# A change to a kernel

A Trainium2 kernel in raw Bass. Each change is traced through the code before it is run; then its result is given, and at the end why.

## The inputs

From the reference program:

~~~python
D_MODEL = 1024
BATCH = 1
SEQ = 1024
DEPTH = 1
D_MIX = D_MODEL
D_A = D_MIX // 2
D_B = D_MIX - D_A
CHUNK = 128
H_A = 4
HD_A = D_A // H_A
H_B = 4
HD_B = D_B // H_B
CONV_W = 31
D_FF = 4 * D_MODEL
IN_COLS = 2 * D_A + 2 * D_B
EPS = 1e-6
DEPTH_2 = 2
N_A_LAYERS = DEPTH_2 // 2
N_B_LAYERS = DEPTH_2 - N_A_LAYERS
QB = 128
DA_HEAD_DIM = 64
DA_HEADS = D_MODEL // (2 * DA_HEAD_DIM)
DA_QK = DA_HEADS * 2 * DA_HEAD_DIM
DA_V = DA_HEADS * 2 * DA_HEAD_DIM
DA_IN = 2 * DA_QK + DA_V + DA_V
LAMBDA_INIT = tuple(0.8 - 0.6 * math.exp(-0.3 * l) for l in range(N_A_LAYERS))
SB_HEAD_DIM = 64
SB_HEADS = D_MODEL // SB_HEAD_DIM
SB_W = SB_HEADS * SB_HEAD_DIM
SB_IN = SB_W + SB_W
ROPE_THETA = 500000.0
ROT_DIM = DA_HEAD_DIM // 4
RMS_EPS = 1e-6
_drawn_inputs = setup_inputs
def setup_inputs(seed=0):
    out = dict(first_inputs(seed))
    for name, value in second_inputs(seed + 1).items():
        if name != "x":
            out[name + "_2"] = value
    return out
def setup_inputs(seed=0):
    import zlib
    import numpy as np
    out = dict(_drawn_inputs(seed))
    spreads = {}
    factors = {'sgu_ln_g': 3.856,
     'sgu_ln_b': 8.0,
     'conv_ln_b': 4.939,
     'a_norm_2': 4.021,
     'a_q_norm_2': 8.0,
     'a_k_norm_2': 8.0,
     'a_lq1_2': 7.542,
     'a_lk1_2': 5.4,
     'a_lk2_2': 4.772,
     'a_subln_2': 6.245,
     'kv_norm_2': 7.005,
     'b_norm_2': 7.102}
    for name, (base, spread) in spreads.items():
        noise = np.random.default_rng([zlib.crc32(name.encode()), seed]).standard_normal(out[name].shape)
        drawn = base * np.exp(spread * noise) if base else spread * noise
        out[name] = __import__('jax').numpy.asarray(drawn.astype(out[name].dtype))
    for name, factor in factors.items():
        out[name] = (out[name] * factor).astype(out[name].dtype)
    return out
~~~

## The kernel

This version passes the check below. Parts that the changes do not touch are left out, as marked.

~~~python
import math
from contextlib import ExitStack
import concourse.bass as bass
from concourse import mybir
F32 = mybir.dt.float32
F16 = mybir.dt.float16
BF16 = mybir.dt.bfloat16
I32 = mybir.dt.int32
ALU = mybir.AluOpType
ACT = mybir.ActivationFunctionType
AX = mybir.AxisListType
P = 128
S = 1024
D = 1024
NT = S // P
# ... lines 16 to 20 left out
TINY = 1.0e-30
EXPONENT = 0x7F800000
# ... lines 23 to 31 left out
    def up(self, *key, by=1):
        self.n += by
        self.value[key] = self.n
        return self.sem, by
    def at(self, *key):
        return self.sem, self.value.get(key, 1)
    def last(self):
        return self.sem, self.n
class Nothing:
    def then_inc(self, sem, by):
        return self
# ... lines 43 to 45 left out
    def wait_ge(self, sem, value):
        if sem and self.passed.get(sem.name, 0) < value:
            self.passed[sem.name] = value
            if self.engine:
                self.engine.wait_ge(sem, value)
    def matmul(self, *a, **k):
        return self.engine.matmul(*a, **k) if self.engine else Nothing()
    def transpose(self, *a):
        return self.engine.transpose(*a) if self.engine else Nothing()
    def dma_start(self, *a):
        return self.engine.dma_start(*a) if self.engine else Nothing()
    def activation(self, *a, **k):
        return self.engine.activation(*a, **k) if self.engine else Nothing()
# ... lines 59 to 66 left out
    def tensor_scalar(self, *a):
        return self.engine.tensor_scalar(*a) if self.engine else Nothing()
# ... lines 69 to 76 left out
    def tensor_reduce(self, *a, **k):
        return self.engine.tensor_reduce(*a, **k) if self.engine else Nothing()
    def reciprocal(self, *a):
        return self.engine.reciprocal(*a) if self.engine else Nothing()
# ... lines 81 to 89 left out
        self.turn, self.place, self.held, self.before, self.emptied = 0, {}, {}, {}, {}
# ... lines 91 to 97 left out
    def take_at(self, key, i):
        self.place[key], self.before[key] = i, self.held.get(i)
        self.held[i] = key
        return self.aps[i]
# ... lines 102 to 104 left out
        up = signal.up(*mark)
        for key in keys:
            self.emptied[key] = signal.last()
        return up
    def free(self, key):
        return self.emptied.get(self.before[key], (None, 0))
# ... lines 111 to 138 left out
def block_kernel(nc, A):
    ctx = ExitStack()
    with ctx:
# ... lines 142 to 144 left out
        def sig(name):
            if name not in signals:
                signals[name] = Signal(ctx.enter_context(nc.semaphore("s_" + name)))
            return signals[name]
# ... lines 149 to 152 left out
        RG = sb("RG", [P, 16384])
# ... lines 154 to 172 left out
        lamt = sb("lamt", [P, 8])
        st = sb("st", [P, 64])
        rs = sb("rs", [P, 64])
        dg = sb("dg", [P, 4, P])
# ... lines 177 to 182 left out
        epst = sb("epst", [P, 1])
        PS = ctx.enter_context(nc.psum_tensor("PS", [P, 4096], F32))
        banks = Banks(PS)
# ... lines 186 to 190 left out
        def col(i, n=1):
            return scl[:, i:i + n]
        def w_col(i, j):
            return col(72 + 3 * (i % 4) + j)
        def w_inv(i):
            return col(48 + i % 3)
# ... lines 197 to 200 left out
        def w_slot(i):
            s = tile_slot(i)
            return RG[:, 4096 * s + 4096:4096 * s + 8192].bitcast(F16)
        def w_wide(i):
            return TILES[i][1] is None
        def w_half(i, s):
            return w_slot(i)[:, 4096 * s:4096 * s + 4096].rearrange("p (k n) -> p k n", k=4 if w_wide(i) else 8)
        def w_raw(i):
            return RG[:, 12288:16384] if i == 1 else RG[:, 0:4096]
        def w_source(i):
            name, c, rows = TILES[i]
            w = A[name][0] if len(A[name].shape) == 3 else A[name]
            w = w[rows:rows + 512, :] if c is None else w[:, c:c + 512]
            return w.rearrange("(k p) n -> p k n", p=P)
        last_product = {}
# ... lines 216 to 220 left out
        def h_rhs(k, n, s):
            return HT[:, 4 * n:4 * n + 4, s, k, :]
# ... lines 223 to 242 left out
        X0 = R2[:, :].rearrange("p (t d) -> p t d", t=NT)
        XS = R3[:, 4096:8192].rearrange("p (t d) -> p t d", t=4)
# ... lines 245 to 248 left out
        V = R3[:, 0:4096].rearrange("p (t d) -> p t d", t=8)
# ... lines 250 to 276 left out
        GG = R0[:, :].rearrange("p (t d) -> p t d", t=8)
        EA = [WS[:, 1024 * i:1024 * i + 1024] for i in range(4)]
        E2 = [WS[:, 4096 + 1024 * i:5120 + 1024 * i] for i in range(3)]
        AT = [OV[:, 0:1024], WS[:, 7168:8192]]
# ... lines 281 to 284 left out
        EB = [WS[:, 1024 * i:1024 * i + 1024] for i in range(4)]
# ... lines 286 to 337 left out
            return halves(len(hs) * width(i))
        def width(i):
            return 128 * (i + 1)
        def down_order(c, n):
            return [("down", c, mi, n) for mi in range(8)]
        ff_middle = {c: down_order(c - 2, 0) + down_order(c - 2, 1) for c in range(2, 8)}
# ... lines 344 to 357 stand in the diff
                        mm = e.matmul(b, w_half(i, ws)[:, k, 128 * m:128 * m + 128], rhs(k, n, hs),
                                      start=(k == 0 and ws + hs == 0), stop=(k == last and ws == 1))
                mm.then_inc(*full.up(*key))
                last_product[i] = key
            def product_n(i, t, key, ready=None):
                b = banks.take(key)
                e.wait_ge(*sig("weight").at(i))
                e.wait_ge(*banks.free(key))
                for k in range(8):
                    if ready:
                        e.wait_ge(*ready(k))
                    for hs, ws in ((0, 0), (0, 1), (1, 0)):
                        mm = e.matmul(b, h_lhs(k, t, hs), w_half(i, ws)[:, k, :],
                                      start=(k == 0 and ws + hs == 0), stop=(k == 7 and hs == 1))
                mm.then_inc(*full.up(*key))
                last_product[i] = key
            def bound(i):
                b = banks.take(("bound", i))
                e.wait_ge(*sig("w_peak").at(i))
                e.wait_ge(*banks.free(("bound", i)))
                e.matmul(b[:, 0:1], ones[:, :], w_col(i, 0), start=True, stop=True).then_inc(*full.up("bound", i))
# ... lines 379 to 381 left out
            def h_ready(name, n):
                if name == "norm1":
                    return lambda k: sig("bank_dve").at("ht", n, k)
                return lambda k: sig("h_low").at(name, n, k)
            def sums(name, n):
                b = banks.take(("sums", name, n))
                e.wait_ge(*sig("square_sum").at(name, n, 7))
                e.wait_ge(*banks.free(("sums", name, n)))
                for j in range(2 if name == "final" else 1):
                    for t in range(4):
                        mm = e.matmul(b[:, 4 * j + t:4 * j + t + 1], squares_at(name, n, 0, j)[:, 128 * t:128 * t + 128],
                                      ones[:, 0:1], start=True, stop=True)
                mm.then_inc(*full.up("sums", name, n))
            def spread(*key):
                b = banks.take(("spread",) + key)
                e.wait_ge(*sig("diagonal").at(*key))
                e.wait_ge(*banks.free(("spread",) + key))
                e.matmul(b, ones[:, :], dg[:, :, :].rearrange("p t q -> p (t q)"),
                         start=True, stop=True).then_inc(*full.up("spread", *key))
            def tokens(name, n, X, places, ks=range(8)):
                for k in ks:
                    b = banks.take_at((name, n, k), places[k])
                    e.wait_ge(*banks.free((name, n, k)))
# ... lines 405 to 432 stand in the diff
                    e.wait_ge(*banks.free(("taps",)))
                    e.transpose(b[:, 0:124], taps_t, ident[0:124, 0:124]).then_inc(*full.up("taps"))
                product_t(0, m, 1, h_rhs, ("val", m, 1), places[m][1], ready=h_ready("norm1", 1))
                product_t(1, m, 1, h_rhs, ("gate", m, 1), places[m][2])
            for c in range(3):
                b = banks.take_at(("line", c), (4, 5, 1)[c])
                e.wait_ge(*sig("constants").at("ones"))
                e.wait_ge(*banks.free(("line", c)))
                e.matmul(b, ones[0:1, :], line_t[:, 512 * c:512 * c + 512],
                         start=True, stop=True).then_inc(*full.up("line", c))
            b = banks.take_at(("sgut",), 6)
            e.wait_ge(*sig("constants").at("sgu_w"))
            e.wait_ge(*banks.free(("sgut",)))
            for h in range(4):
                mm = e.transpose(b[:, 128 * h:128 * h + 128], sguw_t[:, h, :], ident[:, :])
            mm.then_inc(*full.up("sgut"))
            tokens_raw(0)
            for t in range(NT):
                product_n(2, t, ("v", t))
            for mi, n in tile_first:
                product_t(3, mi, n, h_rhs, ("u", mi, n))
            banks.among = range(6)
            for h in range(4):
                for n in range(2):
                    b = banks.take(("sgu", h, n))
                    e.wait_ge(*sig("constants").at("sgu_b"))
                    e.wait_ge(*banks.free(("sgu", h, n)))
# ... lines 460 to 462 left out
                    for c in range(4):
                        t = 4 * n + c
                        e.wait_ge(*sig("v_norm").at(t))
                        mm = e.matmul(b[:, 128 * c:128 * c + 128], V[:, t, 128 * h:128 * h + 128], sguK[:, h, :],
# ... lines 467 to 488 left out
            def centre_sums(mi):
                b = banks.take(("csum", mi))
                e.wait_ge(*banks.free(("csum", mi)))
                for n in range(2):
                    e.wait_ge(*sig("bank_act").at("cent", mi, n))
                    for t in range(4):
                        mm = e.matmul(b[:, 4 * n + t:4 * n + t + 1],
# ... lines 496 to 506 left out
            def out_part(part, n, c, mi, ks=range(4)):
# ... lines 508 to 515 left out
                for k in ks:
# ... lines 517 to 520 left out
                    for ws, hs in ((0, 0), (0, 1), (1, 0)):
                        mm = e.matmul(b, w_half(i, ws)[:, 4 * part + k, 128 * mi:128 * mi + 128],
# ... lines 523 to 560 left out
            def up(c):
                for z, (mi, n) in enumerate(half_first):
                    if c == 0 and z == 1:
                        sums("norm2", 1)
                    if c == 0 and z == 2:
                        spread("norm2", 1)
                    product_t(UP[c], mi, n, h_rhs, ("up", c, mi, n), ready=h_ready("norm2", n))
# ... lines 568 to 585 left out
            def qk_turn(u):
# ... lines 587 to 589 left out
                for h in range(4):
                    mm = e.transpose(b[:, 128 * h:128 * h + 128], qkb(u)[:, 128 * h:128 * h + 128], ident[:, :])
# ... lines 592 to 644 left out
            def turn_a(v, part):
                if 0 <= v < N and part < len(halves(da_width(v))):
# ... lines 647 to 650 left out
                    for x in range(0, n, 128):
                        mm = e.transpose(b[:, x:x + 128], EA[v % 4][:, at + x:at + x + 128], ident[:, :])
                    mm.then_inc(*full.up("ta", v, s))
            N = len(da_groups)
            for u in range(N + 3):
# ... lines 656 to 658 left out
                if u >= 3:
                    v = u - 3
                    i, hs = da_groups[v]
                    for x, h in enumerate(hs):
# ... lines 663 to 667 left out
                        for j in range(i + 1):
                            at = width(i) * x + 128 * j
                            e.wait_ge(*sig("turned_a").at(v, at // 512))
                            mm = e.matmul(bo[:, 128 * (h % 4):128 * (h % 4) + 128], AT[v % 2][:, at:at + 128],
# ... lines 672 to 707 left out
            def gate_turn(i):
                for g in range(2):
# ... lines 710 to 712 left out
                    for k in range(4):
                        at = 512 * g + 128 * k
                        mm = e.transpose(b[:, 128 * k:128 * k + 128], GG[:, i, at:at + 128], ident[:, :])
# ... lines 716 to 718 left out
            def scores(groups):
# ... lines 720 to 728 left out
                for two in range(0, len(items), 2):
# ... lines 730 to 738 left out
                    for u, i, h, z in pair:
                        mm = e.matmul(z[:, w - 128:w], identb[:, :], maskb[:, :], start=False, stop=True,
                                      skip_group_check=True)
                        if two + 2 >= len(items) or len(groups) == 2:
                            if u != groups[0] or len(groups) == 1 or len(pair) == 2:
                                last = mm
# ... lines 745 to 751 left out
            for u in range(N + 2):
# ... lines 753 to 757 left out
                for part in range(2):
                    if 1 <= u < N + 1 and part < len(sb_halves(u - 1)):
# ... lines 760 to 764 left out
                        for x in range(0, n, 128):
                            mm = e.transpose(b[:, x:x + 128], EB[v % 4][:, at + x:at + x + 128], ident[:, :])
                        mm.then_inc(*full.up("tb", v, s))
                    if u >= 2:
# ... lines 769 to 772 left out
                        for x, h, j in blocks[mid:] if part else blocks[:mid]:
# ... lines 774 to 780 left out
                            mm = e.matmul(banks.ap(("pvb", i, g))[:, 64 * (h % 8):64 * (h % 8) + 64],
# ... lines 782 to 787 left out
            for c in range(2):
                for t in range(NT):
# ... lines 790 to 795 left out
                    e.wait_ge(*banks.free(("xr", t, c)))
                    for k in range(4):
                        mm = e.transpose(b[:, 128 * k:128 * k + 128], XB3[:, 4 * c + k, 128 * t:128 * t + 128],
                                         ident[:, :])
                    mm.then_inc(*full.up("xr", t, c))
        def vector(e):
            full, step = sig("bank_full"), sig("dve_step")
            def measure(i):
                e.wait_ge(*sig("raw1" if i == 1 else "raw").at(i))
                e.tensor_reduce(w_col(i, 0), w_raw(i), AX.X, ALU.max,
                                apply_absolute_value=True).then_inc(*sig("w_peak").up(i))
            def power(inv, f, top, bits=14, key=None):
                done = sig("bank_dve") if key else step
                up = banks.empty([key], done, *key) if key else step.up()
                e.tensor_scalar(inv, top, TINY, 2.0 ** -bits, ALU.max, ALU.mult).then_inc(*up)
                e.wait_ge(*done.last())
                e.tensor_scalar(inv.bitcast(I32), inv.bitcast(I32), EXPONENT, None,
                                ALU.bitwise_and).then_inc(*step.up())
                e.wait_ge(*step.last())
                return e.reciprocal(f, inv)
            def low_half(high, low, src, f):
                return e.scalar_tensor_tensor(low, src, f, high, ALU.mult, ALU.subtract)
            def factor(i):
                if i in BOUNDED:
                    key = ("bound", i)
                    e.wait_ge(*full.at(*key))
                    power(w_inv(i), w_col(i, 2), banks.ap(key)[:, 0:1], key=key).then_inc(*sig("w_factor").up(i))
                    return
                e.wait_ge(*sig("w_top").at(i))
                power(w_inv(i), w_col(i, 2), w_col(i, 1)).then_inc(*sig("w_factor").up(i))
# ... lines 826 to 836 stand in the diff
                low_half(s[:, 0:4096], s[:, 4096:8192], w_raw(i), w_col(i, 2)).then_inc(*sig("weight").up(i))
            def feed(i, use):
                if (i, use) in LOW:
                    convert_low(LOW[i, use])
                if (i, use) in MEASURE:
                    measure(MEASURE[i, use])
                if (i, use) in CONVERT:
                    factor(CONVERT[i, use])
            def scale(i, inv, j=0):
                e.wait_ge(*sig("weight").at(i))
                e.tensor_tensor(w_scale(i, j), w_inv(i), inv, ALU.mult).then_inc(*sig("w_scale").up(i, j))
            def h_scale(i, norm):
                at = NORM[norm]
                scale(i, HINV[:, at:at + 1])
            def inverse(name, n):
                e.wait_ge(*sig("root").at(name, n))
                e.reciprocal(rs[:, 4 * n:4 * n + 4], st[:, 4 * n:4 * n + 4]).then_inc(*step.up())
            def diagonal(before, key, r):
                e.wait_ge(*step.last())
                if before:
                    e.wait_ge(*full.at("spread", *before))
                e.tensor_tensor(dg[:, :, :], ident[:, :].rearrange("p (o q) -> p o q", o=1).broadcast_to([P, 4, P]),
                                rs[:, r:r + 4].rearrange("p (t o) -> p t o", o=1).broadcast_to([P, 4, P]),
                                ALU.mult).then_inc(*sig("diagonal").up(*key))
            def normalize(name, n, X, raw, ks=range(8)):
                e.wait_ge(*full.at("spread", name, n))
                b = banks.ap(("spread", name, n))
                for k in ks:
# ... lines 865 to 867 left out
                    e.scalar_tensor_tensor(raw(k), X[:, k, cols512(n)], gain(name, k), b, ALU.mult, ALU.mult).then_inc(*up)
                    if k:
                        normalize_low(name, n, raw, k - 1)
                if k == 7:
                    normalize_low(name, n, raw, 7)
            def normalize_low(name, n, raw, k):
                e.wait_ge(*sig("h_high").at(name, n, k))
                e.tensor_tensor(HT[:, 4 * n:4 * n + 4, 1, k, :], tokens4(raw(k)), HT[:, 4 * n:4 * n + 4, 0, k, :],
                                ALU.subtract).then_inc(*sig("h_low").up(name, n, k))
            def residual(X, k, n, key, i, j=0):
                e.wait_ge(*full.at(*key))
                e.wait_ge(*sig("w_scale").at(i, j))
                x = X[:, k, cols512(n)]
# ... lines 881 to 886 left out
            e.memset(ones[:, :], 1.0).then_inc(*sig("constants").up("ones"))
            e.memset(epst[:, :], EPS).then_inc(*sig("constants").up("eps"))
            e.memset(identb[:, :], 1.0)
            e.wait_ge(*full.at("cols"))
            e.tensor_copy(cols[:, :], banks.ap(("cols",))[:, 0:60]).then_inc(
                *banks.empty([("cols",)], sig("bank_dve"), "cols"))
            e.wait_ge(*sig("bank_dve").last())
            e.tensor_reduce(scl[:, 6:12], cols[:, 0:48].rearrange("p (g k) -> p g k", g=6), AX.X, ALU.max,
# ... lines 895 to 900 stand in the diff
            for a, z in ((0, 2), (3, 6)):
# ... lines 902 to 949 stand in the diff
                for m, w in taps_order[taken[0]:taken[0] + k]:
                    first = turned_taps if m == 3 else 0
                    if w == first + 1:
                        e.wait_ge(*sig("glu").at(m, 1))
                        e.tensor_scalar(MIX[:, 4 + m, :], G[:, m, first:first + S], tap(first, m), gain("conv_b", m),
# ... lines 955 to 960 left out
            def glu(m, n):
                e.wait_ge(*sig("w_scale").at(0, 0))
                e.wait_ge(*sig("bank_act").at("gate", m, n))
                e.wait_ge(*full.at("val", m, n))
                e.scalar_tensor_tensor(G[:, m, PAD + 512 * n:PAD + 512 * n + 512], banks.ap(("val", m, n)), w_scale(0),
                                       sgt[n], ALU.mult, ALU.mult).then_inc(
                    *banks.empty([("val", m, n)], sig("glu"), m, n))
            e.wait_ge(*full.at("ht", 1, 7))
            e.memset(G[:, :, 0:PAD], 0.0).then_inc(*sig("constants").up("pad"))
            e.wait_ge(*sig("small_in").at("all"))
            for j in range(3):
                e.tensor_copy(bias_part, bias).then_inc(*step.up())
                e.wait_ge(*step.last())
# ... lines 974 to 980 left out
                e.wait_ge(*step.last())
            e.tensor_copy(maskb[:, :], mq_t).then_inc(*sig("constants").up("mask_q"))
            e.tensor_tensor(sguw_t, sguw_t, tril_t.rearrange("p (o s) -> p o s", o=1).broadcast_to([P, 4, P]),
                            ALU.mult).then_inc(*sig("constants").up("sgu_w"))
            e.wait_ge(*sig("gain_top").at("conv"))
            e.tensor_scalar(col(28), col(26), math.sqrt(P - 1.0), None, ALU.mult).then_inc(*step.up())
            e.wait_ge(*step.last())
# ... lines 988 to 993 stand in the diff
                    e.wait_ge(*full.at("taps"))
                    e.tensor_copy(taps, banks.ap(("taps",))[:, 0:124]).then_inc(
                        *banks.empty([("taps",)], sig("bank_dve"), "taps"))
                    e.wait_ge(*sig("bank_dve").last())
                if m == 2:
                    run_taps(1)
                    convert_low(2)
                    h_scale(2, "norm1")
                if m:
                    run_taps(3 if m == 2 else 7)
                if m == 1:
                    factor(2)
# ... lines 1006 to 1013 left out
            e.tensor_copy(sguK, banks.ap(("sgut",)).rearrange("p (h t) -> p h t", h=4)).then_inc(
                *banks.empty([("sgut",)], sig("constants"), "sgu_b"))
# ... lines 1016 to 1018 left out
            e.tensor_scalar(subln, LB0[:, 384:512], 1.0 - LAM0, None, ALU.mult).then_inc(*sig("constants").up("subln"))
            e.tensor_tensor_reduce(LB0[:, 128:192], LB0[:, 128:192], LB0[:, 192:256], 1.0, 0.0, ALU.mult, ALU.add,
                                   lamt[:, 0:1])
            e.tensor_tensor_reduce(LB0[:, 256:320], LB0[:, 256:320], LB0[:, 320:384], 1.0, 0.0, ALU.mult, ALU.add,
                                   lamt[:, 1:2]).then_inc(*sig("lambda_sums").up())
# ... lines 1024 to 1034 left out
                e.tensor_tensor(ssc, scl[:, 6:7], scl[:, 7:8], ALU.mult).then_inc(*sig("constants").up("ssc"))
# ... lines 1036 to 1076 left out
            e.tensor_copy(identb[:, :], ident[:, :]).then_inc(*sig("constants").up("identity"))
# ... lines 1078 to 1178 left out
            def up(c):
                for z in range(8):
                    if c == 0 and z == 1:
                        inverse("norm2", 1)
                        diagonal(("norm2", 0), ("norm2", 1), 4)
                    if c == 0 and z in (2, 3):
                        normalize("norm2", 1, XT, lambda k: SQ2n[:, k, :], range(4 * z - 8, 4 * z - 4))
                    feed(UP[c], z + 1)
                    if z == 0:
                        h_scale(UP[c], "norm2")
                    for y in range(z + 1) if c == 0 and z == 3 else [z] if c or z > 3 else []:
                        ff_square(c, y)
                e.wait_ge(*sig("ff_square").last())
                e.tensor_reduce(col(112 + c % 2), col(96 + 8 * (c % 2), 8), AX.X,
                                ALU.max).then_inc(*sig("ff_peak").up(c))
# ... lines 1194 to 1407 left out
                    e.tensor_reduce(w_col(31, 0), col(112, 4), AX.X, ALU.max).then_inc(*sig("w_peak").up(31))
# ... lines 1409 to 1476 left out
            e.tensor_copy(maskb[:, :], OV[:, 2048:2176]).then_inc(*sig("constants").up("mask_s"))
# ... lines 1478 to 1488 left out
            for u in range(N + 3):
# ... lines 1490 to 1518 left out
                if u >= 3 and sb_groups[u - 3][1][-1] == 15:
                    i = sb_groups[u - 3][0]
                    e.wait_ge(*sig("g_gated").at(i, 1))
                    e.tensor_reduce(col(24 + i), GG[:, i, :], AX.X, ALU.max,
                                    apply_absolute_value=True).then_inc(*sig("g_peak").up(i))
# ... lines 1524 to 1543 left out
        def scalar(e):
# ... lines 1545 to 1560 left out
            def square(name, n, k, X, ready):
                e.wait_ge(*ready)
                for j in range(2 if name == "final" else 1):
# ... lines 1564 to 1566 left out
                    e.activation(squares_at(name, n, k, j), X[:, k, cols512(n)], ACT.Square, scale=scale_).then_inc(
                        *sig("square").up(name, n, k, j))
            def root(name, n):
                e.wait_ge(*full.at("sums", name, n))
                e.wait_ge(*sig("constants").at("eps"))
                e.activation(st[:, 4 * n:4 * n + 4], banks.ap(("sums", name, n))[:, 0:4], ACT.Sqrt, bias=epst[:, 0:1],
                             scale=1.0 / D).then_inc(*banks.empty([("sums", name, n)], sig("root"), name, n))
            def normalize(name, n, raw, ks=range(8), ready=None):
                if ready:
                    e.wait_ge(*ready)
                for k in ks:
                    e.wait_ge(*sig("h_raw").at(name, n, k))
                    e.copy(HT[:, 4 * n:4 * n + 4, 0, k, :], tokens4(raw(k))).then_inc(*sig("h_high").up(name, n, k))
            def bank_high_act(key):
                e.wait_ge(*full.at(*key))
                e.activation(bank_high(key), banks.ap(key), ACT.Copy, scale=2.0 ** -20).then_inc(
                    *sig("bank_high").up(*key))
            def total(i):
                e.wait_ge(*sig("raw1" if i == 1 else "raw").at(i))
                if i == 2:
                    e.wait_ge(*sig("weight").at(1))
                if 3 <= i < 7:
                    e.wait_ge(*full.at(*last_product.get(i - 3, ())))
                out = R3[:, 0:2048].bitcast(F16) if i == 7 else w_slot(i)[:, 0:4096]
                if i == 7:
# ... lines 1592 to 1597 stand in the diff
                    *sig("rows_in").up("all" if name == "conv_ln_b" else name, by=16))
            def tokens_root(n):
                for t in range(4 * n, 4 * n + 4):
                    e.wait_ge(*sig(f"x_in{t}").at())
                    if n and t == 4:
                        e.wait_ge(*full.at("ht", 0, 7))
                    e.activation(XS[:, t % 4, :], X0[:, t, :], ACT.Square, accum_out=mx[:, t:t + 1]).then_inc(
                        *sig("x_square").up(t))
                e.wait_ge(*sig("constants").at("eps"))
                e.wait_ge(*sig("x_square").at(4 * n + 3))
                e.activation(st[:, 4 * n:4 * n + 4], mx[:, 4 * n:4 * n + 4], ACT.Sqrt, bias=epst[:, 0:1],
                             scale=1.0 / D).then_inc(*sig("x_root").up(n))
            def tokens_high(n, ks=range(8)):
                for k in ks:
                    key = ("ht", n, k)
                    e.wait_ge(*full.at(*key))
                    e.wait_ge(*sig("gains").at(0))
                    e.activation(HT[:, 4 * n:4 * n + 4, 0, k, :], tokens4(banks.ap(key)), ACT.Copy,
                                 scale=gain("norm1", k)).then_inc(*sig("ht_high").up(n, k))
            def tokens_raw(n):
                for k in range(0, 8, 2 if n else 1):
# ... lines 1619 to 1639 stand in the diff
                e.wait_ge(*sig("w_scale").at(1, 0))
                if m:
                    e.wait_ge(*sig("glu").at(m - 1, n))
                e.activation(sgt[n], banks.ap(("gate", m, n)), ACT.Sigmoid, scale=w_scale(1)).then_inc(
                    *banks.empty([("gate", m, n)], sig("bank_act"), "gate", m, n))
            for m in range(4):
# ... lines 1646 to 1651 left out
            tokens_raw(0)
            total(3)
            e.wait_ge(*sig("lambda_sums").at())
            e.activation(lamt[:, 2:4], lamt[:, 0:2], ACT.Exp).then_inc(*sig("lambda_exp").up())
            for t in range(NT):
                e.wait_ge(*full.at("v", t))
                e.wait_ge(*sig("w_scale").at(2, 0))
                if t == 0:
                    e.wait_ge(*sig("lambda_sums").at())
                    e.wait_ge(*sig("constants").at("sgu_b"))
                e.activation(V[:, t, :], banks.ap(("v", t)), ACT.Gelu, scale=w_scale(2)).then_inc(
# ... lines 1663 to 1690 left out
            def gated_highs(n):
                e.wait_ge(*sig("gated_factor").at())
                e.wait_ge(*full.at("sgu", 3, 1))
                for k in (0, 2):
                    e.activation(MH[0][:, 0, k:k + 2, cols512(n)], MIX[:, k:k + 2, cols512(n)], ACT.Copy,
                                 scale=col(92)).then_inc(*sig("gated_high").up(n, k))
# ... lines 1697 to 1703 left out
            def centre_root(mi):
                c = 24 + 8 * mi
                e.wait_ge(*full.at("csum", mi))
                e.activation(st[:, c:c + 8], banks.ap(("csum", mi))[:, 0:8], ACT.Sqrt, bias=epst[:, 0:1],
                             scale=1.0 / P).then_inc(*banks.empty([("csum", mi)], sig("bank_act"), "csum", mi))
# ... lines 1709 to 1714 left out
            def mix_high(mi, ns=range(2)):
                for n in ns:
# ... lines 1717 to 1719 left out
                    e.activation(MH[1][:, 0, mi, cols512(n)], MIX[:, 4 + mi, cols512(n)], ACT.Copy,
                                 scale=col(30)).then_inc(*sig("mix_high").up(n, mi))
# ... lines 1722 to 1760 left out
            def up(c):
                for z in range(8):
                    if c == 0 and z == 1:
                        root("norm2", 1)
                    if c == 0 and z in (2, 3):
                        normalize("norm2", 1, lambda k: SQ2n[:, k, :], range(4 * z - 8, 4 * z - 4))
                    feed(UP[c], z + 1)
                    for y in range(z + 1) if c == 0 and z == 3 else [z] if c or z > 3 else []:
                        ff_relu(c, y)
                    if c == 0 and z == 4:
                        total(7)
            def split_f(c):
                e.wait_ge(*sig("ff_factor").at(c))
                e.wait_ge(*(full.at("down", c - 2, 7, 1) if c > 1 else full.at("out", 1, 1, 1, 3)))
                for n in range(2):
                    e.activation(FH[c % 2][:, 0, :, cols512(n)], FT[:, :, cols512(n)], ACT.Copy,
                                 scale=col(114 + c % 2)).then_inc(*sig("f_high").up(c, n))
            def final_roots(n):
                c = 4 * n
                e.wait_ge(*full.at("sums", "final", n))
                e.activation(st[:, c:c + 4], banks.ap(("sums", "final", n))[:, 0:4], ACT.Sqrt, bias=epst[:, 0:1],
                             scale=1.0 / D).then_inc(*sig("final_root").up(n))
                e.wait_ge(*sig("bank_dve").at("final", n))
                e.activation(st[:, 8 + c:12 + c], st[:, 16 + c:20 + c], ACT.Sqrt, bias=epst[:, 0:1],
                             scale=1.0 / D).then_inc(*sig("final_root2").up(n))
# ... lines 1786 to 2026 left out
            for c in range(2):
                for t in range(NT):
# ... lines 2029 to 2033 left out
                    e.activation(OUT[t][:, cols512(c)], banks.ap(key), ACT.Copy,
                                 scale=col(96 + 2 * t + c)).then_inc(*banks.empty([key], sig("bank_act"), *key))
                    if (c, t) == (0, 3):
                        convert(41)
        def gpsimd(e):
            def across(top, peak):
                return e.partition_all_reduce(top, peak, P, bass.bass_isa.ReduceOp.max)
            def measure(i):
                if i in BOUNDED:
                    return
                e.wait_ge(*sig("w_peak").at(i))
                across(w_col(i, 1), w_col(i, 0)).then_inc(*sig("w_top").up(i))
            def total(i):
                e.wait_ge(*sig("w_sum").at(i))
                across(w_col(i, 1), w_col(i, 0)).then_inc(*sig("w_top").up(i))
            def feed(i, use):
                if (i, use) in MEASURE:
                    measure(MEASURE[i, use])
# ... lines 2052 to 2054 left out
                    if k > 1:
                        e.wait_ge(*sig("square_sum_0" if j == 0 and name == "final" else "square_sum").at(name, n, k - 1))
                    if k:
                        acc = squares_at(name, n, 0, j)
                        e.tensor_tensor(acc, acc, squares_at(name, n, k, j), ALU.add).then_inc(
                            *sig("square_sum_0" if j == 0 and name == "final" else "square_sum").up(name, n, k))
# ... lines 2061 to 2067 stand in the diff
            across(col(90), col(86)).then_inc(*sig("gated_top").up())
            total(6)
            for n in range(2):
                for k in range(8):
                    add_square("norm2", n, k)
            total(7)
            def up(c):
                for z in range(8):
                    feed(UP[c], z + 1)
                e.wait_ge(*sig("ff_peak").at(c))
                across(col(121 + c % 2), col(112 + c % 2)).then_inc(*sig("ff_top").up(c))
# ... lines 2079 to 2126 left out
            across(col(124), col(123)).then_inc(*sig("o_top").up())
            measure(31)
# ... lines 2129 to 2143 left out
            measure(40)
            for i in range(NT):
                e.wait_ge(*sig("g_peak").at(i))
                across(col(32 + i), col(24 + i)).then_inc(*sig("g_top").up(i))
            measure(41)
        def sync(e):
            def load(i):
                name = "raw1" if i == 1 else "raw"
                if i > 1:
                    e.wait_ge(*sig("weight").at(0 if i == 2 else i - 1))
                e.dma_start(w_raw(i).rearrange("p (k n) -> p k n", k=4 if w_wide(i) else 8),
# ... lines 2155 to 2161 stand in the diff
            e.dma_start(tril_t, A["c_tril"]).then_inc(*sig("small_in").up(by=16))
            e.dma_start(mq_t, A["c_mq"]).then_inc(*sig("small_in").up(by=16))
            e.dma_start(taps_t, flat("conv_w").rearrange("w (k p) -> (w k) p", p=P)).then_inc(*sig("small_in").up(by=16))
            for name, (c, n) in LINE.items():
                a = flat(name)
                e.dma_start(line_t[:, c:c + n], a.rearrange("(o n) -> o n", o=1)).then_inc(
                    *sig("small_in").up(by=16))
            for j in range(3):
                e.dma_start(bias[j:j + 1, :].rearrange("o (h t) -> o h t", h=4),
                            flat("sgu_b").rearrange("(o h) t -> o h t", o=1)).then_inc(*sig("small_in").up(by=16))
            e.dma_start(sguw_t, A["sgu_w"][0].rearrange("h t s -> t h s")).then_inc(*sig("small_in").up("all", by=16))
            for i in range(2, 32):
                load(i)
            e.wait_ge(*sig("bank_full").at("za", len(da_groups) - 1, 1))
            e.wait_ge(*sig("spilled").at())
            e.dma_start(R3[:, 0:8192], xs).then_inc(*sig("x_back").up(by=16))
            for i in range(32, 42):
                load(i)
            e.wait_ge(*sig("bank_full").at("zb", len(sb_groups) - 1))
            e.wait_ge(*sig("spilled2").at())
            for i in range(4):
                e.dma_start(XB3[:, :, 256 * i:256 * i + 256],
                            xs2.rearrange("p (k n) -> p k n", k=8)[:, :, 256 * i:256 * i + 256]).then_inc(
                    *sig(f"x_back{i}").up(by=16))
            od = A["out"][0].rearrange("(t p) d -> p t d", p=P)
            for c in range(2):
                for t in range(NT):
                    e.wait_ge(*sig("bank_dve").at("xr", t, c))
                    e.dma_start(od[:, t, cols512(c)], OUT[t][:, cols512(c)]).then_inc(*sig("out").up(by=16))
# ... lines 2191 to 2222 left out
def constants():
# ... lines 2224 to 2226 left out
    row, col = i[:, None], i[None, :]
# ... lines 2228 to 2255 left out
~~~

## The check

Each version is built for the chip and then run in the instruction-level simulator with its race detector on. The run must end, and the outputs must be finite and agree with the reference within bounds. A version can fail by a data race, a semaphore race, a deadlock, NaN or inf, wrong values, a read of memory that it has not written, or a refusal by the build. The simulator fills memory that was never written with NaN and refuses most reads of bytes that still belong to an earlier tile.

## Change 1, to the kernel above

~~~diff
--- before.py
+++ after.py
@@ -344,14 +344,12 @@
         ff_end = [down_order(6, 0), down_order(7, 0), down_order(6, 1) + down_order(7, 1)]
         def tensor(e):
             full = sig("bank_full")
-            def product_t(i, m, n, rhs, key, bank=None, ready=None, by_half=False):
+            def product_t(i, m, n, rhs, key, bank=None, ready=None):
                 b = banks.take(key) if bank is None else banks.take_at(key, bank)
-                e.wait_ge(*(sig("weight").at(i, 0) if by_half else sig("weight").at(i)))
+                e.wait_ge(*sig("weight").at(i))
                 e.wait_ge(*banks.free(key))
                 last = 3 if w_wide(i) else 7
                 for k in range(last + 1):
-                    if by_half and k == 4:
-                        e.wait_ge(*sig("weight").at(i))
                     if ready:
                         e.wait_ge(*ready(k))
                     for ws, hs in ((0, 0), (0, 1), (1, 0)):
@@ -405,28 +403,57 @@
                     for t in range(4):
                         mm = e.transpose(b[:, 128 * t:128 * t + 128], X(t)[:, 128 * k:128 * k + 128], ident[:, :])
                     mm.then_inc(*full.up(name, n, k))
-            def tokens_scaled(n):
-                e.wait_ge(*sig("x_scaled").at(n, 3))
-                tokens("ht", n, lambda t: XS[:, t, :], (4, 5, 6, 7, 4, 5, 6, 7) if n else range(8))
+            def tokens_scaled(ks):
+                e.wait_ge(*sig("x_scaled").at(3))
+                tokens("ht", 1, lambda t: XS[:, t, :], (4, 5, 6, 7, 4, 5, 6, 7), ks)
+            def tokens_turned():
+                e.wait_ge(*sig("diagonal").at("tokens"))
+                for k in range(8):
+                    b = banks.take_at(("ht", 0, k), k)
+                    e.wait_ge(*banks.free(("ht", 0, k)))
+                    for t in range(4):
+                        mm = e.matmul(b[:, 128 * t:128 * t + 128], X0[:, t, 128 * k:128 * k + 128], dg[:, t, :],
+                                      start=True, stop=True)
+                    mm.then_inc(*full.up("ht", 0, k))
+            def first_values():
+                out = [banks.take_at(("val", m, 0), m) for m in range(2)]
+                for q in range(4):
+                    e.wait_ge(*sig("w_high").at(0, q))
+                    for m in range(2):
+                        if q == 0:
+                            e.wait_ge(*banks.free(("val", m, 0)))
+                        for k in (2 * q, 2 * q + 1):
+                            e.wait_ge(*h_ready("norm1", 0)(k))
+                            for s in range(2):
+                                e.matmul(out[m], w_half(0, 0)[:, k, 128 * m:128 * m + 128], h_rhs(k, 0, s),
+                                         start=(k + s == 0), stop=False)
+                for m in range(2):
+                    for k in range(8):
+                        e.wait_ge(*(sig("weight").at(0, k // 2) if k < 6 else sig("weight").at(0)))
+                        mm = e.matmul(out[m], w_half(0, 1)[:, k, 128 * m:128 * m + 128], h_rhs(k, 0, 0),
+                                      start=False, stop=(k == 7))
+                    mm.then_inc(*full.up("val", m, 0))
+                    last_product[0] = ("val", m, 0)
             def tokens_raw(n, ks=range(8)):
-                tokens("xt", n, lambda t: X0[:, 4 * n + t, :], (4, 5, 6, 7, 4, 5, 6, 7) if n else (7, 3, 2, 0, 4, 5, 1, 6),
+                tokens("xt", n, lambda t: X0[:, 4 * n + t, :], (4, 5, 6, 7, 5, 6, 7, 5) if n else (7, 3, 2, 0, 4, 5, 1, 6),
                        ks)
             e.wait_ge(*sig("ident_in").at())
             b = banks.take(("cols",))
             e.wait_ge(*sig("rows_in").at("all"))
             e.wait_ge(*banks.free(("cols",)))
             e.transpose(b[:, 0:60], rows_t, ident[0:60, 0:60]).then_inc(*full.up("cols"))
-            tokens_scaled(0)
-            product_t(0, 0, 0, h_rhs, ("val", 0, 0), 0, ready=h_ready("norm1", 0), by_half=True)
-            product_t(0, 1, 0, h_rhs, ("val", 1, 0), 1)
-            tokens_scaled(1)
+            tokens_turned()
+            first_values()
+            tokens_scaled(range(4))
             product_t(0, 2, 0, h_rhs, ("val", 2, 0), 2)
+            tokens_scaled(range(4, 8))
+            product_t(0, 3, 0, h_rhs, ("val", 3, 0), 3)
             tokens_raw(1, range(4))
-            product_t(0, 3, 0, h_rhs, ("val", 3, 0), 3)
-            tokens_raw(1, range(4, 8))
             places = [(4, 5, 6), (7, 0, 4), (5, 1, 6), (7, 2, 0)]
             for m in range(4):
                 product_t(1, m, 0, h_rhs, ("gate", m, 0), places[m][0])
+                if m == 0:
+                    tokens_raw(1, range(4, 8))
                 if m == 0:
                     b = banks.take_at(("taps",), 7)
                     e.wait_ge(*sig("small_in").at("all"))
@@ -826,11 +853,27 @@
             def convert(i):
                 factor(i)
                 convert_low(i)
-            def first_low(j):
-                e.wait_ge(*sig("w_high").at(0, j))
-                s, a = w_slot(0), 2048 * j
-                low_half(s[:, a:a + 2048], s[:, 4096 + a:6144 + a], w_raw(0)[:, a:a + 2048], w_col(0, 2)).then_inc(
-                    *(sig("weight").up(0) if j else sig("weight").up(0, 0)))
+            def first_peak(j):
+                e.wait_ge(*(sig("raw").at(0, 1) if j else sig("raw0").at(0, 0)))
+                up = sig("w_peak").up(0) if j else step.up()
+                e.tensor_reduce(w_col(0, j), w_raw(0)[:, 2048 * j:2048 * j + 2048], AX.X, ALU.max,
+                                apply_absolute_value=True).then_inc(*up)
+                if j == 0:
+                    e.wait_ge(*step.last())
+                    e.tensor_scalar(w_col(0, 0), w_col(0, 0), TINY, None, ALU.max).then_inc(*sig("w_peak").up(0, 0))
+            def first_factor():
+                e.wait_ge(*sig("w_top").at(0))
+                e.tensor_scalar(w_inv(0), col(78), col(79), 2.0 ** -14, ALU.max, ALU.mult).then_inc(*step.up())
+                e.wait_ge(*step.last())
+                e.tensor_scalar(w_inv(0).bitcast(I32), w_inv(0).bitcast(I32), EXPONENT, None,
+                                ALU.bitwise_and).then_inc(*step.up())
+                e.wait_ge(*step.last())
+                e.reciprocal(w_col(0, 2), w_inv(0)).then_inc(*sig("w_factor").up(0))
+            def first_low(q):
+                e.wait_ge(*sig("w_high").at(0, q))
+                s, a = w_slot(0), 1024 * q
+                low_half(s[:, a:a + 1024], s[:, 4096 + a:5120 + a], w_raw(0)[:, a:a + 1024], w_col(0, 2)).then_inc(
+                    *(sig("weight").up(0) if q == 3 else sig("weight").up(0, q)))
             def convert_low(i):
                 e.wait_ge(*sig("w_high").at(i))
                 s = w_slot(i)
@@ -895,6 +938,9 @@
                             apply_absolute_value=True)
             e.tensor_reduce(scl[:, 24:26], cols[:, 52:60].rearrange("p (g k) -> p g k", g=2), AX.X, ALU.max,
                             apply_absolute_value=True).then_inc(*sig("gain_peak").up())
+            e.wait_ge(*sig("x_root").at(0))
+            e.reciprocal(rs[:, 0:4], st[:, 0:4]).then_inc(*step.up())
+            diagonal((), ("tokens",), 0)
             e.wait_ge(*sig("gain_top").at("norms"))
             power(HINV, scl[:, 18:24], scl[:, 12:18], 9).then_inc(*step.up())
             e.wait_ge(*step.last())
@@ -902,48 +948,47 @@
                 g = cols[:, 8 * a:8 * z].rearrange("p (g k) -> p g k", k=8)
                 e.tensor_tensor(g, g, scl[:, 18 + a:18 + z].rearrange("p (g o) -> p g o", o=1).broadcast_to([P, z - a, 8]),
                                 ALU.mult).then_inc(*sig("gains").up(a))
-            def tokens_scale(n):
-                e.wait_ge(*sig("x_root").at(n))
-                e.reciprocal(rs[:, 4 * n:4 * n + 4], st[:, 4 * n:4 * n + 4]).then_inc(*step.up())
+            def tokens_scale():
+                e.wait_ge(*sig("x_root").at(1))
+                e.reciprocal(rs[:, 4:8], st[:, 4:8]).then_inc(*step.up())
                 e.wait_ge(*step.last())
-                if n:
-                    e.wait_ge(*full.at("ht", 0, 7))
                 for t in range(4):
-                    e.tensor_scalar(XS[:, t, :], X0[:, 4 * n + t, :], rs[:, 4 * n + t:4 * n + t + 1], None,
-                                    ALU.mult).then_inc(*sig("x_scaled").up(n, t))
+                    e.tensor_scalar(XS[:, t, :], X0[:, 4 + t, :], rs[:, 4 + t:5 + t], None,
+                                    ALU.mult).then_inc(*sig("x_scaled").up(t))
             def tokens_low(n, k):
                 key = ("ht", n, k)
                 e.wait_ge(*sig("ht_high").at(n, k))
                 e.scalar_tensor_tensor(HT[:, 4 * n:4 * n + 4, 1, k, :], tokens4(banks.ap(key)), gain("norm1", k),
                                        HT[:, 4 * n:4 * n + 4, 0, k, :], ALU.mult, ALU.subtract).then_inc(
                     *banks.empty([key], sig("bank_dve"), *key))
-            def tokens_raw(n):
-                for k in range(1, 8, 2):
+            def tokens_raw(n, ks):
+                for k in ks:
                     e.wait_ge(*full.at("xt", n, k))
                     e.tensor_copy(XT[:, k, cols512(n)], banks.ap(("xt", n, k))).then_inc(
                         *banks.empty([("xt", n, k)], sig("bank_dve"), "xt", n, k))
-            tokens_scale(0)
-            measure(0)
+            first_peak(0)
+            first_peak(1)
             tokens_low(0, 0)
-            factor(0)
-            tokens_low(0, 1)
-            tokens_low(0, 2)
+            first_factor()
+            for k in range(1, 5):
+                tokens_low(0, k)
             first_low(0)
-            tokens_low(0, 3)
-            tokens_low(0, 4)
+            tokens_low(0, 5)
             first_low(1)
-            for k in range(5, 8):
-                tokens_low(0, k)
-            tokens_scale(1)
+            tokens_low(0, 6)
+            first_low(2)
+            tokens_low(0, 7)
+            first_low(3)
+            tokens_scale()
             h_scale(0, "norm1")
-            for k in range(3):
-                tokens_low(1, k)
             factor(1)
-            for k in range(3, 8):
+            for k in range(4):
                 tokens_low(1, k)
             convert_low(1)
             h_scale(1, "norm1")
-            tokens_raw(1)
+            for k in range(4, 8):
+                tokens_low(1, k)
+            tokens_raw(1, (1, 3))
             def tap(w, m):
                 return taps[:, 4 * w + m:4 * w + m + 1]
             def run_taps(k):
@@ -988,6 +1033,7 @@
             e.tensor_tensor(col(28), col(28), col(27), ALU.add).then_inc(*step.up())
             e.wait_ge(*step.last())
             power(col(29), col(30), col(28)).then_inc(*sig("mix_factor").up())
+            tokens_raw(1, (5, 7))
             for m in range(4):
                 glu(m, 0)
                 if m == 0:
@@ -1592,6 +1638,8 @@
                     e.wait_ge(*full.at("out", 0, 1, 1, 3))
                 e.activation(out, w_raw(i), ACT.Abs, accum_out=w_col(i, 0)).then_inc(*sig("w_sum").up(i))
             e.dma_start(ident[:, :], A["c_ident"]).then_inc(*sig("ident_in").up(by=16))
+            e.wait_ge(*sig("constants").at("eps"))
+            e.activation(lamt[:, 6:7], epst[:, 0:1], ACT.Sqrt)
             for name, r in ROWS.items():
                 a = flat(name)
                 e.dma_start(rows_t[r:r + a.shape[0] // P, :], a.rearrange("(k p) -> k p", p=P)).then_inc(
@@ -1619,21 +1667,21 @@
                     e.wait_ge(*full.at("xt", n, k))
                     e.copy(XT[:, k, cols512(n)], banks.ap(("xt", n, k))).then_inc(
                         *banks.empty([("xt", n, k)], sig("bank_act"), "xt", n, k))
-            def first_high(j):
+            def first_high(q):
                 e.wait_ge(*sig("w_factor").at(0))
-                a = 2048 * j
-                e.activation(w_slot(0)[:, a:a + 2048], w_raw(0)[:, a:a + 2048], ACT.Copy, scale=w_col(0, 2)).then_inc(
-                    *sig("w_high").up(0, j))
+                a = 1024 * q
+                e.activation(w_slot(0)[:, a:a + 1024], w_raw(0)[:, a:a + 1024], ACT.Copy, scale=w_col(0, 2)).then_inc(
+                    *sig("w_high").up(0, q))
             tokens_root(0)
-            tokens_high(0, range(5))
-            first_high(0)
-            tokens_high(0, range(5, 6))
-            first_high(1)
-            tokens_high(0, range(6, 8))
+            tokens_high(0, range(4))
+            for q in range(4):
+                first_high(q)
+                tokens_high(0, [4 + q])
             tokens_root(1)
             total(1)
-            tokens_high(1)
+            tokens_high(1, range(4))
             convert(1)
+            tokens_high(1, range(4, 8))
             tokens_raw(1)
             def gate(m, n):
                 e.wait_ge(*full.at("gate", m, n))
@@ -2061,7 +2109,8 @@
             e.wait_ge(*sig("gain_peak").at())
             across(scl[:, 12:18], scl[:, 6:12]).then_inc(*sig("gain_top").up("norms"))
             across(scl[:, 26:28], scl[:, 24:26]).then_inc(*sig("gain_top").up("conv"))
-            measure(0)
+            e.wait_ge(*sig("w_peak").at(0))
+            across(col(78, 2), col(72, 2)).then_inc(*sig("w_top").up(0))
             for i in range(1, 6):
                 total(i)
             e.wait_ge(*sig("gated_peak").at())
@@ -2155,7 +2204,11 @@
                             w_source(i)).then_inc(*sig(name).up(i, by=16))
             for t in range(NT):
                 if t == 4:
-                    load(0)
+                    for j in range(2):
+                        e.dma_start(w_raw(0)[:, 2048 * j:2048 * j + 2048].rearrange("p (k n) -> p k n", k=4),
+                                    w_source(0)[:, 4 * j:4 * j + 4, :]).then_inc(
+                            *(sig("raw").up(0, 1, by=16) if j else sig("raw0").up(0, 0, by=16)))
+                    e.wait_ge(*sig("x_in1").at())
                 e.dma_start(X0[:, t, :], A["x"][0, 128 * t:128 * t + 128, :]).then_inc(*sig(f"x_in{t}").up(by=16))
             load(1)
             e.dma_start(cent, A["c_cent"]).then_inc(*sig("small_in").up(by=16))
~~~

### Trace

1. Hunks, in order:
   - PE `product_t` loses `by_half`.
   - PE adds `tokens_turned` (X0, dg, banks 0-7) and `first_values` (banks 0 and 1, `w_high(0,q)`, `weight(0,q)`). `tokens_scaled` is split, xt places become (4,5,6,7,5,6,7,5), and xt 4-7 move behind gate(0,0).
   - DVE adds `first_peak` (cols 72, 73), `first_factor` (cols 78, 79, 48, 74) and `first_low` by quarters.
   - DVE adds an early reciprocal into rs[0:4] and a diagonal.
   - DVE `tokens_scale` covers only tokens 4-7. The low halves are reordered, and `tokens_raw` takes ks, with (5,7) run later.
   - ACT adds a Sqrt into `lamt[:, 6:7]` and `first_high` by quarters, and moves `convert(1)`.
   - Pool reduces two columns into cols 78-79.
   - SP loads tile 0 as two DMAs (`raw0`, `raw`) and waits on x_in1.

2. Tile 0 load. Half j fills `w_raw(0)[:, 2048j:2048j+2048]` from k = 4j..4j+3, which is 4*512 columns. Together they give the old layout. `raw0` reaches 16 from half 0 alone. Could `raw` >= 16 be met by another DMA? The next on that semaphore is load(2), which waits for `weight.at(0)`, issued after both peaks. So each in-flight half has its own semaphore, and the Trainium skill's DMA page warning about a shared one does not apply.

3. Peaks. `first_peak(0)` writes col 72 (step), waits `step.last()`, then clamps col 72 with TINY: w_peak 1. `first_peak(1)` writes col 73: w_peak 2. Pool waits `w_peak.at(0)`, key (0,), value 2. `col(78, 2)` receives both maxima. `first_factor` takes max(col 78, col 79)*2^-14, and col 78 is at least TINY, so zero is excluded. The exponent mask and reciprocal each follow a step wait. This is `power` with the same value.

4. Do cols 78-79 collide with tile 2? `w_col(2,0)` is 72+6 = 78. ACT `total(2)` writes it after `e.wait_ge(*sig("weight").at(1))`. DVE posts weight(1) after `first_factor`, whose first instruction was waited on through step. Pool writes col 79 for tile 2 only after w_sum(2). Closed.

5. Quarters. q=0 writes fp16 columns 0..1023, which is k = 0,1 of the high half; q=3 writes 3072..4095, k = 6,7. The low half goes to 4096+a. The counts for `weight` are (0,0)=1, (0,1)=2, (0,2)=3, (0,)=4. PE waits for k//2 below k=6 and for 4 at k=6,7. load(2) and `product_t(0,2..)` wait for 4. They match.

6. `tokens_turned`. out[f,q] = sum over p of X0[p,t,f]*dg[p,t,q], which is x[q,f]*rs[q], the scaled transpose. dg is posted as ("tokens",) and waited under that key. Who orders X0 for PE? ACT `tokens_root(0)` waits x_in0..3, then x_root, then DVE, then diagonal. Does DVE know that ident has landed? It waited `full.at("cols")`, before which PE waited `ident_in`. Each of the four matmuls into a bank has start=True on its own 128 columns. That clears bits but not data, and nothing accumulates there.

7. Does a later diagonal overwrite dg while PE reads it? DVE afterwards waits on `full.at("xt", 1, 1)`, a later PE completion on that counter, and the Trainium skill's TensorE page has matmuls completing in program order. Closed. The early DVE stop at `x_root.at(0)` needs ACT, which needs only eps and x. eps is a memset ahead of every DVE wait shown here, so ACT's new wait before the rows DMAs makes no ring.

8. `first_values`. Both banks are taken, and each free wait comes at q=0 before its start matmul: bank 0 after ht(0,0), bank 1 after ht(0,1). The groups lie in different banks, so start in one leaves the other alone. Products are high*high, high*low and low*high, as before. `start=(k + s == 0)` is true once and `stop` once at the end.

9. Is there a ring among ACT, DVE and PE here? ACT: high 0-3, fh0, high4, fh1, high5, fh2, high6, fh3, high7. DVE: low0, factor, low1-4, fl0, low5, fl1, low6, fl2, low7, fl3. Each DVE wait of a low or an fl names an ACT item that depends only on PE's ht(0,k) and on w_factor; the factor waits for Pool's `w_top`, which follows the two peaks. PE finished all eight ht(0,k) before the first value, each in its own bank. low0 before the factor needs only high0. No ring.

10. XS. DVE no longer writes it for tokens 0-3, so the removed `full.at("ht", 0, 7)` guarded a reader that is gone. ACT squares t=4..7 reuse the slots after its own `x_square.at(3)` wait. DVE writes XS after x_root(1), which follows x_square(7). PE waits `x_scaled.at(3)` = 4.

11. Second half. PE: ht(1,0..3) in 4-7, val2 in 2, ht(1,4..7) in 4-7 after DVE low(1,0..3), val3 in 3, xt(1,0..3) in 4-7, gate(0,0) in 4. DVE low(1,0..3) precedes `convert_low(1)`, and ACT `convert(1)` precedes high(1,4..7), so `convert_low(1)` never waits on ht(1,4). factor(1) needs w_sum(1), which ACT posts before high(1,0). No ring.

12. The xt places. xt4 in 5 after xt1 (DVE), xt5 in 6 after xt2 (ACT), xt6 in 7 after xt3 (DVE), xt7 in 5 after xt4 (ACT). Then taps in 7 after xt6, val(0,1) in 5 after xt7, gate(0,1) in 6 after xt5. ACT drains 0,2,4,6 before its gates. DVE drains 1,3 and later 5,7 before `glu(0, 0)`. gate(0,0) needs weight(1), posted before DVE's xt waits. Every bank has one drain ahead of its next writer, and xt(0,*) is drained wholly by ACT (`2 if n else 1`), so no DVE call is missing.

13. Work now allowed earlier. The G pad memset may run while PE still reads X0 tiles 4-7 for xt(1,4..7). Its kept wait `full.at("ht", 1, 7)` covers XS readers. ACT's gate(0,0) into `sgt[0]` is ordered after xt(1,6), no longer after xt(1,7). Whether G or sgt lies over X0 is in left-out lines. X0 tiles 0-3 are still needed by the later `tokens_raw(0)`, so only an overlap with the upper half could matter. Nothing printed shows one. glu(0,0) itself comes after DVE's xt(1,7).

14. The Sqrt into `lamt[:, 6:7]` reads epst after its wait. The printed uses of lamt are columns 0-3; other uses are left out. New operands are SBUF or PE-to-PSUM, and Pool touches only scl.

15. Weighing. Data values, semaphore counts and bank hand-overs all close. The riskiest new access is PE's xt(1,7) in bank 5, reused twice, closed by `banks.free` on xt(1,4) and then on xt(1,7). The remaining doubt is the unseen placement of G and sgt against X0's upper half. The forecast is a pass.

Verdict before the run: it passes the check (chance of passing: 82 in 100).

### Result

The version passed the check. It also gave the right result on a Trainium2 chip.

## Why change 1 passed

A near version failed with a data race:

~~~text
RaceCondition: Single-core race (core 0)
READ(RG) without proper synchronization with prior op WRITE(RG) which is DVE instruction #31, but this READ is only synchronized with DVE instructions through #30.
[cut]
~~~

From that version to this one:

~~~diff
--- before.py
+++ after.py
@@ -430,5 +430,5 @@
                 for m in range(2):
                     for k in range(8):
-                        e.wait_ge(*sig("weight").at(0, k // 2))
+                        e.wait_ge(*(sig("weight").at(0, k // 2) if k < 6 else sig("weight").at(0)))
                         mm = e.matmul(out[m], w_half(0, 1)[:, k, 128 * m:128 * m + 128], h_rhs(k, 0, 0),
                                       start=False, stop=(k == 7))
~~~

The easiest place to break is the last low quarter of weight tile 0. `first_low(3)` posts with `sig("weight").up(0)`, so key (0, 3) is never recorded. `at` returns `self.value.get(key, 1)`, so a wait on that key asks for 1, not 4. The wrapper's `wait_ge` then drops it, because `self.passed` already holds 3 from `weight.at(0, 2)`.

The near version did exactly this through `sig("weight").at(0, k // 2)` at k = 6 and 7. PE could then read `w_half(0, 1)[:, k, ...]` before the fourth quarter was written. The message gives READ(RG), with DVE instruction #31 unsynchronized and #30 synchronized. Likely #31 is `first_low(3)`. Likely #30 is `tokens_low(0, 7)`, issued just before it, which PE had already waited for through `h_ready("norm1", 0)(7)`.

This version uses `sig("weight").at(0)` when k is 6 or 7. Key (0,) holds 4, so PE waits for all four quarters, in both the m = 0 and m = 1 groups. The first three keys hold 1, 2 and 3, each covering two k values of the low half.

The rule comes from the code: a wait must name a recorded key, since an unknown one silently means 1. The message confirms the missing order.

The trace in hindsight. The forecast was right. Step 5 decided it: it set the recorded counts 1, 2, 3 and 4 against PE's waits and found 4 at k = 6 and 7. It did not mention the default of 1 for an unknown key, and step 15 named bank 5 as the riskiest access instead.

Step 9 is false in "depends only on PE's ht(0,k) and on w_factor". `tokens_high` also waits for `sig("gains").at(0)`. DVE posts that before `first_peak`, so there is still no ring.

Steps 13 and 14 rested on left-out lines for the placement of G and sgt and for other uses of lamt. The simulator pass settles those doubts for the checker, and the correct result on the chip is consistent with it.

To carry over. When a conversion is split into more pieces and the last piece keeps the old key, check that every key a wait computes was recorded by an `up`, because here `at` gives 1 for an unknown key and the wait vanishes.
